# A change to a kernel

A Trainium2 kernel in Tile. Each change is traced through the code before it is run; then its result is given, and at the end why.

## The inputs

From the reference program:

~~~python
D_MODEL = 1024
BATCH = 1
SEQ = 1024
DEPTH = 1
GRID_W = 64
CTX_LEN = 256
MIX_WIDTH = D_MODEL
POOL_WIDTH = MIX_WIDTH // 2
N_POOL_GROUPS = 4
POOL_GROUP_DIM = POOL_WIDTH // N_POOL_GROUPS
POOL_WINDOWS = (2, 4, 8, 16)
ATTN_WIDTH = MIX_WIDTH - POOL_WIDTH
N_HEADS = 8
HEAD_DIM = ATTN_WIDTH // N_HEADS
NA_KH = 8
NA_KW = 16
NA_QB = 16
NA_KB = 32
NA_NCB = GRID_W // NA_QB
D_FF = 4 * D_MODEL
N_MOD = 6
EPS = 1e-6
kernel_name = 'hybrid_pool_natten_dit_block'
_drawn_inputs = setup_inputs
def setup_inputs(seed: int = 0) -> dict:
    key = jax.random.key(seed)
    ks = jax.random.split(key, 17)
    D = D_MODEL
    nrm = jax.random.normal
    return {
        'x': nrm(ks[0], (BATCH, SEQ, D), jnp.float32),
        'c': nrm(ks[1], (BATCH, D), jnp.float32),
        'ctx': nrm(ks[2], (BATCH, CTX_LEN, D), jnp.float32),
        'c_ctx': nrm(ks[3], (D,), jnp.float32),
        'w_mod': nrm(ks[4], (DEPTH, D, N_MOD * D), jnp.float32) * (0.5 * D ** -0.5),
        'b_mod': nrm(ks[5], (DEPTH, N_MOD * D), jnp.float32) * 0.02,
        'g_pre_mix': 1.0 + 0.1 * nrm(ks[6], (DEPTH, D), jnp.float32),
        'g_post_mix': 1.0 + 0.1 * nrm(ks[7], (DEPTH, D), jnp.float32),
        'g_pre_mlp': 1.0 + 0.1 * nrm(ks[8], (DEPTH, D), jnp.float32),
        'g_post_mlp': 1.0 + 0.1 * nrm(ks[9], (DEPTH, D), jnp.float32),
        'w_in': nrm(ks[10], (DEPTH, D, POOL_WIDTH + 3 * ATTN_WIDTH), jnp.float32) * D ** -0.5,
        'pool_w': nrm(ks[11], (DEPTH, N_POOL_GROUPS, POOL_GROUP_DIM, POOL_GROUP_DIM), jnp.float32) * POOL_GROUP_DIM ** -0.5,
        'pool_scale': 1.0 + 0.1 * nrm(ks[12], (DEPTH, POOL_WIDTH), jnp.float32),
        'rpb': 0.1 * nrm(ks[13], (DEPTH, N_HEADS, 2 * NA_KH - 1, 2 * NA_KW - 1), jnp.float32),
        'w_out': nrm(ks[14], (DEPTH, MIX_WIDTH, D), jnp.float32) * MIX_WIDTH ** -0.5,
        'w_mlp_in': nrm(ks[15], (DEPTH, D, D_FF), jnp.float32) * D ** -0.5,
        'w_mlp_out': nrm(ks[16], (DEPTH, D_FF, D), jnp.float32) * D_FF ** -0.5,
    }
def setup_inputs(seed=0):
    import zlib
    import numpy as np
    out = dict(_drawn_inputs(seed))
    spreads = {}
    factors = {'rpb': 8.0}
    for name, (base, spread) in spreads.items():
        noise = np.random.default_rng([zlib.crc32(name.encode()), seed]).standard_normal(out[name].shape)
        drawn = base * np.exp(spread * noise) if base else spread * noise
        out[name] = __import__('jax').numpy.asarray(drawn.astype(out[name].dtype))
    for name, factor in factors.items():
        out[name] = (out[name] * factor).astype(out[name].dtype)
    return out
~~~

## The kernel

This version passes the check below. Parts that the changes do not touch are left out, as marked.

~~~python
from contextlib import ExitStack, contextmanager
from itertools import chain, islice
import numpy as np
import concourse.bass as bass
import concourse.tile as tile
from concourse import mybir
from concourse.masks import make_identity
from concourse._compat import with_exitstack
F32 = mybir.dt.float32
F32R = mybir.dt.float32r
AF = mybir.ActivationFunctionType
ALU = mybir.AluOpType
PSUM = bass.MemoryType.PSUM
DRAM = bass.MemoryType.DRAM
P = 128
D = 1024
KT = D // P
SEQ = 1024
NT = SEQ // P
CTX = 256
GW = 64
NH = 8
HD = 64
# ... lines 24 to 28 left out
BIG = 3.0e38
QR, QC = 16, 8
NM = GW // QC
NLOC = 3 * P
NKEY = NLOC + CTX
# ... lines 34 to 65 left out
        of = w[:, :, :, :, q]
# ... lines 67 to 78 left out
def hybrid_block(ctx, tc, x, ctx_in, w_mod, mod_pages, w_u, b_mod, gp1, gp2, w_in, pool_w, rpb, w_out, w1, w2, vectors,
                 mask, edge, out):
    nc = tc.nc
    sub, mul, add = ALU.subtract, ALU.mult, ALU.add
    const = ctx.enter_context(tc.tile_pool(name="const", bufs=1))
    wraw = ctx.enter_context(tc.tile_pool(name="wraw", bufs=4))
    whl = ctx.enter_context(tc.tile_pool(name="whl", bufs=8))
# ... lines 86 to 90 left out
    def sm(name, n, bufs=1):
        return small.tile([P, n], F32, tag=name.split("_")[0], name=name, bufs=bufs)
# ... lines 93 to 108 left out
    tiles = lambda a: a.rearrange("(m p) d -> m p d", p=P)
# ... lines 110 to 117 left out
        nc.scalar.activation(junk, src, AF.Square, scale=D ** -0.5, accum_out=ms)
# ... lines 119 to 161 left out
    def add_to(to, more):
        nc.gpsimd.dma_start(to, more, accum_op=add)
# ... lines 164 to 171 left out
    def modulated(tmp, name, src, scale, shift, hi, lo, n, on_act=False, kept=None):
# ... lines 173 to 206 left out
    def mod_gate(name, acc, g, bank):
        nc.vector.tensor_tensor(acc[:, :256], mod_sums_of(name, acc, bank), g, mul)
# ... lines 209 to 217 left out
    ps_t = ctx.enter_context(tc.tile_pool(name="ps_t", bufs=2, space=PSUM))
    def lasting(name):
        return ps_t.tile([P, 512], F32, tag="T", name=name)
    sx = cst("sx", [P, KT])
    a2, s2 = cst("a2", [P, KT]), cst("s2", [P, KT])
    with tc.tile_pool(name="ps1", bufs=6, space=PSUM) as ps1, tc.tile_pool(name="tmp1", bufs=3) as tmp:
        def bank(name):
            if name[:2] == "pm" or name in ("pxt5", "pxb2", "pxb3", "pxb4", "pxb5", "pct2", "pct3"):
                return lasting(name)
            return ps1.tile([P, 512], F32, tag="mm", name=name)
# ... lines 228 to 281 left out
        def turned(to, n, k):
# ... lines 283 to 304 left out
        s1 = [cst(f"s1{v}", [P, KT]) for v in range(2)]
# ... lines 306 to 345 left out
        def latent_high(b, k, copy):
            h = hx[b][k] = page(f"hx{b}_{k}", F32R)
            src, scale, shift = xT[k][:, b * 512 : (b + 1) * 512], a1[0][:, k : k + 1], s1[0][:, k : k + 1]
# ... lines 349 to 359 left out
        def passes(b, js, k, n, of=None):
            if not pus[b]:
                pus[b] += [bank(f"pu{j}_{b}") for j in js]
            low, r = ((0, hx[b][k][:, :512]), (1, hx[b][k][:, :512]), (0, hx[b][k][:, 512:]))[n]
# ... lines 364 to 398 left out
        for _ in range(4):
# ... lines 400 to 518 left out
        pxb[1] = bank("pxb5")
# ... lines 520 to 569 left out
        def in_weights(name, raw, kk):
            return high_low(f"{name}{kk}", raw[kk], 1.0 if kk < 2 else -1.0)
        raw_k = [load(f"wk{kk}", pair(w_in, kk, 1024, 512)) for kk in range(KT // 2)]
# ... lines 573 to 577 left out
        def stored_sum(name, place, a, b):
            stored[name] = dram.tile([P, 4, 512], F32, tag=f"tok{name}", name=f"tok{name}")
            for i, (to, ai, bi) in enumerate(zip(quarter(place), quarter(a), quarter(b))):
                nc.vector.tensor_tensor(to, ai, bi, add)
                nc.sync.dma_start(stored[name][:, i], to)
# ... lines 583 to 592 left out
        def combined_more(n, block):
            for of in "KQ":
                add_to(combined[n, of], combined[block, of] if (block, of) in combined else weight_block(block, of))
# ... lines 596 to 601 left out
        for _ in stored_sum("S1", "A22", "A21", "A22"):
            pass
        for _ in stored_sum("S3", "A21", "A21", "A11"):
            pass
        combined_more("T1", "B11")
        sums = chain(stored_sum("S2", "A11", "A22", "A11"), stored_sum("S4", "A12", "A12", "A11"))
        for _ in islice(sums, 4):
            pass
        pus[1] += [bank(f"pu{j}_1") for j in (2, 3)]
        for k in range(2):
            some_sums(1, (2, 3), k)
        pct = [bank(f"pct{kk}") for kk in range(KT // 2)]
# ... lines 614 to 620 left out
        def context(k):
# ... lines 622 to 625 left out
            modulated(tmp, f"hc{k}", pct[k // 2][:, (k % 2) * 256 : (k % 2) * 256 + 256], a1[1][:, k : k + 1],
                      s1[1][:, k : k + 1], hi, lo, 256, on_act=True)
            hc.append((hi, lo, page_of[-1][:, o : o + 512]))
        page_of, raw_v = [], []
        for what, n in (("w", 0), ("c", 0), ("c", 1), ("s", 2), ("c", 2), ("c", 3), ("w", 1), ("c", 4), ("c", 5), ("w", 2),
# ... lines 631 to 636 left out
            else:
                for _ in islice(sums, n):
# ... lines 639 to 641 left out
        for _ in sums:
# ... lines 643 to 652 left out
        accs = {}
        kept_row = dram.tile([P, D], F32, tag="row", name="row")
        def mod_parts(name, c, n):
            accs[name] = mod_begin(name, c, page)
            yield
            for k in range(n):
                mod_add(accs[name], mod_part(name, c, k), sx, k)
                if name == "sh" and k == KT - 1:
                    nc.gpsimd.dma_start(kept_row, accs[name])
                yield
        def column_sums(name, acc, bank):
            nc.scalar.copy(acc[:, :256], mod_sums_of(name, acc, bank))
        def columns_of(name, to):
            nc.gpsimd.dma_start(to, gates[name].rearrange("o (k p) -> p (o k)", p=P))
        scale2 = cst("sc2", [P, KT])
        rest.append(mod_parts("sh", 3, KT))
        rest.append(mod_parts("sc", 4, KT // 2))
# ... lines 670 to 675 left out
        pwh, pwl = (tmp.tile([P, 512], F32R, tag=f"pw{n}", name=f"pw{n}", bufs=1) for n in "hl")
        dT = []
        def pooled(g, up):
            w = WINDOWS[g]
            lo, hi = w // 2, w - 1 - w // 2
            bufs = [page(f"sa{g}"), page(f"sb{g}")]
            cur, span, i = up, 1, 0
            while span < w:
                nxt = bufs[i % 2]
# ... lines 685 to 688 left out
            ed = tmp.tile([P, 16], F32, tag="ed", name=f"ed{g}", bufs=2)
# ... lines 690 to 697 left out
            dp = bufs[i % 2]
# ... lines 699 to 707 left out
        def difference(g):
            differences[g] = pooled(g, up[g]).rearrange("p (r m c) -> p m r c", r=QR, m=NM)
# ... lines 710 to 712 left out
        def context_keys(j, ks):
            if j not in pkc:
                pkc[j] = bank(f"pkc{j}")
            for k in ks:
                hi, lo = (wk(wgt, k, n, j * P, P) for n in range(2))
                products = [(pkc[j][:, :512], hi, hc[k][2]), (pkc[j][:, :CTX], lo, hc[k][0])]
                for n, (ps, w, h) in enumerate(products if k < KT - 1 else products[::-1]):
                    nc.tensor.matmul(ps, w, h, start=(k == 0 and n == 0), stop=(k == KT - 1 and n == 1))
        def context_kept(j):
            nc.scalar.copy(kc[:, j], pkc[j][:, :CTX])
# ... lines 723 to 731 left out
        for kk in range(KT // 2):
            wgt.append(in_weights("wv", raw_v, kk))
            if kk == 1:
# ... lines 735 to 739 left out
        mix = {n: [None] * 4 for n in ("A11", "A12", "A22", "S1", "S2", "S3", "S4")}
        def pool_out(g):
            y = pools[g] = page(f"y{g}")
            for b in range(2):
                ps = bank(f"py{g}_{b}")
# ... lines 745 to 747 left out
                nc.scalar.activation(y[:, b * 512 : (b + 1) * 512], ps, AF.Identity, scale=npcol[:, g : g + 1])
        def pool_mixed(g):
            mp = mix["A11"][g] = wraw.tile([P, 1024], F32R, tag="raw", name=f"mix0_{g}")
# ... lines 751 to 762 left out
        with tc.issue_after(last[ET.DVE]), tc.issue_after(last[ET.Activation]):
            for i in range(2):
                ps = bank(f"pvc{i}")
                token_group(ps, wgt, ctx_tok(i))
                nc.scalar.copy(vcp[:, i * 512 : (i + 1) * 512], ps)
# ... lines 768 to 774 left out
        rows_of = {n: [(hx[b][k][:, :512], hx[b][k][:, 512:]) for k in range(4 * kh, 4 * kh + 4)]
                   for n, b, kh in (("A11", 0, 0), ("A12", 0, 1), ("A22", 1, 1))}
        def token_raw(name):
            raw = [tmp.tile([P, 512], F32, tag="t", name=f"{name}r{i}", bufs=7) for i in range(4)]
# ... lines 779 to 794 left out
        def pair_split(i):
            n, of = pairs[i]
            scale = 1.0 if of == "K" else -HD ** -0.5
            weights[n, of] = high_low(f"w{of}{n}", raws.pop(i), scale if n == "B11" else -scale)
        rows = [("sc", 4, k) for k in range(4, KT)] + [("a", 2, k) for k in range(KT)]
        def row_load(i):
            raws[rows[i]] = mod_part(*rows[i])
        def row_sum(i):
            name, _, k = rows[i]
            if name not in accs:
                accs[name] = mod_begin(name, 2, page)
            mod_add(accs[name], raws.pop(rows[i]), sx, k)
        plan = ("ww", "wr", "wr", "wr", "r", "wr", "r", "wr", "r", "w", "", "wr", "", "wr", "r", "w", "r", "w", "", "w", "", "w")
        turns = {"w": iter([(pair_load, pair_split, i) for i in range(len(pairs))]),
                 "r": iter([(row_load, row_sum, i) for i in range(len(rows))])}
        ring = [next(turns[c]) for c in "".join(plan)]
        assert next(turns["r"], None) is None and next(turns["w"], None) is None
        loads, uses = iter(ring), iter(ring)
        def fetch(n=1):
            for get, _, i in islice(loads, n):
                get(i)
# ... lines 816 to 826 left out
        for n, m in enumerate((4, 5, 6, 7, 0, 1, 2, 3)):
            ps = bank(f"pv{m}")
            token_group(ps, wgt, lat_tok(m // 4, m % 4))
            nc.scalar.copy(vp[m // 2][:, (m % 2) * 512 : (m % 2) * 512 + 512], ps)
# ... lines 831 to 848 left out
            if n == 6:
# ... lines 850 to 852 left out
                sraw["S1"] = token_raw("S1")
        vb = [vp[m // 2][:, (m % 2) * 512 : (m % 2) * 512 + 512] for m in range(NM)]
        tabs, msk = [], []
        def mask_page():
            mskp = page("msk")[:, : 2 * NLOC]
            nc.sync.dma_start(mskp, mask)
            msk.append(mskp.rearrange("p (a i r c) -> p a i r c", a=2, i=3, r=QR))
        def tables(j):
            if j < 2:
                tabs.append([page(f"tab{j}{e}") for e in range(2)])
                for t in tabs[j]:
                    nc.gpsimd.memset(t[:, NLOC:NKEY], 0.0)
# ... lines 865 to 871 left out
            for e in range(2):
                uv = u[:, e, : QR * TC].rearrange("p (r c) -> p r c", c=TC)
                t = tabs[j % 2][e]
                for a, o in ((1, 0), (0, NKEY)):
# ... lines 876 to 882 left out
        def apart(src, hi, lo, pool):
# ... lines 884 to 886 left out
            (nc.scalar.copy if pool == "lo" else nc.gpsimd.tensor_copy)(hi, src)
# ... lines 888 to 890 left out
        def key_parts(j, b, spare=False, pool=False):
            if kparts[j] is None:
# ... lines 893 to 901 left out
        def result(of, j, b):
            if of == "K":
                if kT[j] is None:
                    kT[j] = page(f"kT{j}")
                return kT[j][:, b * 512 : (b + 1) * 512]
            if qT[j][b] is None:
# ... lines 908 to 911 left out
        operand = {"P1": ("A11", "B11"), "P2": ("A12", "B21"), "P6": ("S2", "T2"), "P5": ("S1", "T1"), "P3": ("S4", "B22"),
                   "P7": ("S3", "T3"), "P4": ("A22", "T4")}
        def kept_product(name, of, j, src):
# ... lines 915 to 917 left out
            if name == "P1":
                nc.scalar.copy(out(0, 1), src)
            elif name == "P2":
                nc.scalar.copy(out(0, 0), src)
# ... lines 922 to 927 left out
            elif name == "P7":
# ... lines 929 to 931 left out
        def half_product(name, of, j, banks):
            a, w = operand[name]
            seventh(banks[j], j, a, weights[w, of], name not in ("P2", "P3", "P4"))
        products = [(n, of) for n in ("P1", "P2", "P6", "P5", "P3") for of in "KQ"] + [("P7", "K"), ("P4", "K")]
        pool_order.__exit__(None, None, None)
        with in_order(ET.PE, ET.Pool, ET.Activation, ET.DVE, ET.SP) as pooling:
            banks = {of: [bank(f"p{of}{j}") for j in range(2)] for of in "KQ"}
            use(-1)
            for step, (n, of, j) in enumerate([(n, of, j) for n, of in products for j in range(2)]):
                half_product(n, of, j, banks[of])
                use(step)
                if step in (5, 9, 17):
                    name = {5: "S1", 9: "S4", 17: "S3"}[step]
                    parts = token_operand(name, sraw[name])
                if step in (5, 7, 9, 11, 17, 19):
                    next(parts)
                    next(parts)
                if step in (7, 11):
                    name = {7: "S4", 11: "S3"}[step]
                    sraw[name] = token_raw(name)
                if step == 14:
                    mask_page()
                if step == 20:
                    for _ in tables(0):
                        pass
                if step in (21, 22):
                    for g in range(2):
                        pool_mixed(2 * (step - 21) + g)
                kept_product(n, of, j, banks[of][j])
                if step == 10:
                    kcs += [page(f"kc{n}", F32R) for n in "hl"]
                    split(kcp, *kcs)
                if step == 22:
                    key_parts(0, 0, True)
    with (
        tc.tile_pool(name="ps_s", bufs=2, space=PSUM) as ps_s,
        tc.tile_pool(name="ps_o", bufs=1, space=PSUM) as ps_o,
        tc.tile_pool(name="att", bufs=1) as att,
# ... lines 970 to 976 stand in the diff
            j, m = units[i]
            inner = 0 < m < NM - 1
            n = NKEY if inner else 4 * P
            o = 1 if m == 0 else 0
            q = qparts[j, m // 4]
            ck = [a[:, j * CTX : (j + 1) * CTX] for a in kcs]
            cols = slice((m % 4) * P, (m % 4 + 1) * P)
            heads = [slice(e * HD, (e + 1) * HD) for e in range(2)]
            S = [ps_s.tile([P, 1024], F32, tag="S", name=f"S{j}_{m}_{e}") for e in range(2)]
            ts = slice((m - 1) * P, (m + 2) * P) if inner else slice((m + o - 1) * P, (m + o + 1) * P)
            local = [a[:, ts] for a in kparts[j]]
            parts = ((128, local), (512, ck)) if inner else ((0, ck), (256, local))
            for c0, k in parts:
                for n_q, n_k in ((0, 0), (0, 1), (1, 0)):
# ... lines 991 to 1015 stand in the diff
            sp = probs[i, e]
            nc.scalar.activation(sp, sp, AF.Exp, bias=least[i, e], scale=-1.0, accum_out=sums[i][:, e : e + 1])
        def share(i):
            ri = sm(f"ri_{i}", 2, 3)
            nc.vector.reciprocal(ri, sums[i])
            shares[i] = att.tile([P, P], F32, tag="ri", name=f"rb{i}", bufs=2)
# ... lines 1022 to 1030 stand in the diff
                for h, hs in enumerate(halves):
                    nc.tensor.transpose(to(h), src(hs), ident[hs, hs])
            both(lambda h: sides[h][:, :HD], lambda hs: shares[i][hs])
            for e in range(2 if inner else 0):
                both(lambda h: sides[h][:, (e + 1) * HD : (e + 2) * HD], lambda hs: probs[i, e][hs, 4 * P : 5 * P])
            for c in range(4):
                for e in range(2):
                    o = (4 * e + c) * HD
                    both(lambda h: t[h][:, o : o + HD], lambda hs: probs[i, e][hs, c * P : (c + 1) * P])
        def fifth_kept(i):
            n = (3 if 0 < units[i][1] < NM - 1 else 1) * HD
            fifths[i] = att.tile([P, 384], F32, tag="px", name=f"px{i}", bufs=4).rearrange("p (h t) -> p h t", h=2)
            for h in range(2):
                nc.scalar.copy(fifths[i][:, h, :n], sides[h][:, :n])
        def turn_kept(i, h, copy):
            if h == 0:
                turns[i] = page(f"pt{i}").rearrange("p (e i t) -> p e i t", e=2, i=4)
            copy(turns[i].rearrange("p e i t -> p (e i) t")[:, :, h * HD : (h + 1) * HD],
                 turned[i][h].rearrange("p (a t) -> p a t", a=8))
        def values(i):
            j, m = units[i]
            vc = [vcp[:, 0:512], vcp[:, 512:1024]]
            if 0 < m < NM - 1:
                vs = vb[m - 1 : m + 2] + vc
            else:
                o = 1 if m == 0 else 0
                vs = vc + vb[m + o - 1 : m + o + 1]
            cols = slice((i % 2) * P, (i % 2 + 1) * P)
            for c, v in enumerate(vs):
                for e in range(2):
                    f = (2 * j + e) * HD
                    nc.tensor.matmul(pa[e * HD : (e + 1) * HD, cols], v[:, f : f + HD],
                                     turns[i][:, e, c] if c < 4 else fifths[i][:, :, (e + 1) * HD : (e + 2) * HD],
                                     start=(c == 0), stop=(c == len(vs) - 1))
        def weighed(i):
            j, m = units[i]
            if m == 0:
                heads[j] = page(f"f{j}")
            to = heads[j].rearrange("p (m h t) -> p m h t", h=2, t=HD)[:, m, ::-1, ::-1]
            nc.vector.tensor_tensor(to, pa[:, (i % 2) * P : (i % 2 + 1) * P].rearrange("p (h t) -> p h t", h=2),
                                    fifths[i][:, :, :HD], mul)
# ... lines 1072 to 1078 stand in the diff
                apart(src, hi, lo, True)
                return
            nc.scalar.copy(hi, src)
            lows.append(lambda: nc.vector.tensor_tensor(lo, src, hi.bitcast(F32), sub))
        def low():
            while lows:
                lows.pop(0)()
        def mixed_split(j, pool=False):
            mp = mix["A12"][j] = page(f"mix0_{4 + j}", F32R)
            high(heads[j][:, :512], mp[:, :512], mp[:, 512:], pool)
        def weight_split(n, pool=False):
            kk, cs = kks[n // 2], slice(n % 2 * 512, n % 2 * 512 + 512)
            if n % 2 == 0:
                wo[kk] = [whl.tile([P, 1024], F32R, tag="hl", name=f"wo0_{kk}{x}") for x in "hl"]
            hi, lo = wo[kk]
            high(raw_o[0, kk][:, cs], hi[:, cs], lo[:, cs], pool)
        def weight_load(h, kk):
            raw_o[h, kk] = page(f"wor{h}_{kk}")
            nc.sync.dma_start(raw_o[h, kk].rearrange("p (a f) -> p a f", a=2), pair(w_out, kk, h * 512, 512))
        ssm = [sm(f"ssm{h}", NT) for h in range(2)]
        mp1 = {}
        def out_sums(ps, a, w, t, begin):
            for k in range(4):
                mp = mix[a][k]
                three(ps, mp[:, t * P : (t + 1) * P], mp[:, 512 + t * P : 512 + (t + 1) * P],
                      wk(w, k, 0, 0, 512), wk(w, k, 1, 0, 512), begin and k == 0, k == 3, more=not begin)
# ... lines 1105 to 1110 left out
        def out_operand(name, k, src):
            mp = mix[name][k] = page(f"{name}_{k}", F32R)
            split(src, mp[:, :512], mp[:, 512:])
        def halves_of(name):
            both = [page(f"{name}{i}") for i in range(2)]
            return [both[t // 2][:, (t % 2) * 512 : (t % 2) * 512 + 512] for t in range(4)]
        both = [page(f"ss{i}") for i in range(2)]
        sa2 = [both[k // 2][:, (k % 2) * 512 : (k % 2) * 512 + 512] for k in range(4)]
        s3, s1a = [p[:, :512] for p in pools], [p[:, 512:] for p in pools]
        def out_load(name, row, col, pool=None):
            raw = page(name) if pool is None else pool.tile([P, 1024], F32, tag="raw", name=name)
            nc.sync.dma_start(halved(raw), out_block(row, col))
            return raw
        halved = lambda t: t.rearrange("p (a f) -> p a f", a=2)
        out_block = lambda kk, col: pair(w_out, kk, col * 512, 512)
        first_pool = in_order(ET.Pool)
        first_pool.__enter__()
        last_queries = [bank(f"pqv{j}") for j in range(2)]
        with in_order(ET.PE, ET.Activation, ET.DVE, ET.SP) as projected:
            def last_query(n, j):
                half_product(n, "Q", j, last_queries)
                kept_product(n, "Q", j, last_queries[j])
            query_parts(0, 0, True)
            key_parts(0, 1)
            query_parts(1, 0, True, True)
            with tc.issue_after(pooling[ET.Pool]):
# ... lines 1137 to 1143 stand in the diff
            table = [None] + [tables(j) for j in (1, 2, 3)]
            built = lambda j: next(table[j])
            out_of = lambda n: mod_out(n, accs[n])
            jobs = {0: [(built, 1), (key_parts, 1, 0), (key_parts, 1, 1)], 1: [(built, 1)], 2: [(built, 1)], 3: [(built, 1)],
                    4: [(built, 1)], 5: [(out_of, "a")], 6: [(out_of, "sc")], 7: [(query_parts, 1, 1, True, True)],
                    8: [(mixed_split, 0, True)], 9: [(built, 2), (out_of, "sh")],
                    10: [(columns_of, "sc", scale2), (built, 2)], 12: [(columns_of, "sh", s2), (built, 2)],
                    13: [(built, 2), (built, 2)], 14: [(query_parts, 3, 0, False, True)],
                    16: [(mixed_split, 1, True)], 17: [(query_parts, 2, 1, True, True)],
                    18: [(built, 3), (key_parts, 3, 0, False, True)], 20: [(built, 3), (built, 3)],
# ... lines 1154 to 1175 stand in the diff
                    mod_gate("a", accs["a"], gain, rest_of_bank)
                    accs["sh"] = page("accsh2")
                    nc.sync.dma_start(accs["sh"], kept_row)
                if i == 5:
                    column_sums("sc", accs["sc"], rest_of_bank)
                if i == 8:
                    column_sums("sh", accs["sh"], rest_of_bank)
                if i in (5, 6):
# ... lines 1184 to 1236 stand in the diff
            t2 = [out_load(f"to2_{kk}w", kk, 1, wraw) for kk in (2, 3)]
            t4 = [out_load(f"to4_{kk}w", kk, 0, wraw) for kk in (2, 3)]
            for i in range(2):
                add_to(t2[i], t1[i])
            add_to(heads[3][:, :512], sa2[3])
            for i in range(2):
                add_to(halved(t3[i]), out_block(i, 1))
            for i in range(2):
                add_to(t4[i], t2[i])
            first_pool.__exit__(None, None, None)
            wt1 = [high_low(f"to1_{t}", t1[t]) for t in range(2)]
            junk = lambda t: att.tile([P, NKEY], F32, tag="sp", name=f"jo0_{t}", bufs=6)[:, :512]
            out_operand("S2", 0, sa2[0])
            out_kept(0, 0, x[0], junk(0))
            out_operand("S2", 1, sa2[1])
            out_operand("S1", 3, s1a[3])
            out_kept(0, 1, x[1], junk(1))
            out_operand("S2", 2, sa2[2])
            out_operand("S2", 3, sa2[3])
            for t in (2, 3):
                out_kept(0, t, x[t], junk(t))
    with tc.tile_pool(name="ps2", bufs=6, space=PSUM) as ps2:
      def bank(name):
          if (name[:3] in ("phv", "pyi") or name in ("poz_0", "poz_1") or name[:2] == "px" and name[-2:] in ("_3", "_7")
                  or name in ("pyy_3", "pyv_3", "pyz_3")):
              return lasting(name)
          return ps2.tile([P, 512], F32, tag="mm", name=name)
      with ExitStack() as tmp2:
        tmp = tmp2.enter_context(tc.tile_pool(name="tmp2", bufs=4))
        out_weights = lambda name, raw: [high_low(f"{name}_{i}", r) for i, r in enumerate(raw)]
        def out_junk(h, t):
            return tmp.tile([P, 512], F32, tag="t", name=f"jo{h}_{t}")
        def out_less(h, t, a, b):
            c = tmp.tile([P, 512], F32, tag="z", name=f"co{h}_{t}", bufs=7)
# ... lines 1271 to 1279 left out
        def out_bank_sums(name, a, w):
            ps = [bank(f"{name}_{t}") for t in range(4)]
            for t in range(4):
                out_sums(ps[t], a, w, t, True)
# ... lines 1284 to 1297 left out
        def row_squared(t):
            root[t] = sm(f"sx_{t}", 1, 4)
# ... lines 1300 to 1306 left out
        s5, u2 = halves_of("so5_"), s1
        with tc.issue_after(projected[ET.DVE]), tc.issue_after(projected[ET.Activation]), in_order(ET.Activation, ET.DVE) as added:
            z = out_bank_sums("poz", "S1", wt1)
            wt2 = out_weights("to2", t2)
            y = out_bank_sums("poy", "S2", wt2)
            for k in range(4):
                out_operand("S4", k, heads[k][:, :512])
                if k == 1:
                    nc.scalar.copy(s5[0], z[0])
            for k in range(4):
                out_operand("S3", k, s3[k])
                if k < 3:
                    nc.scalar.copy(s5[k + 1], z[k + 1])
            wb22 = out_weights("bo22", b22)
            for t in range(4):
                out_operand("A22", t, heads[t][:, 512:])
                nc.vector.tensor_tensor(u2[t], y[t], u2[t], add)
                nc.vector.tensor_tensor(s5[t], u2[t], s5[t], sub)
            wt3 = out_weights("to3", t3)
            for t in range(4):
                row_load(t)
                out_sums(z[t], "S4", wb22, t, False)
# ... lines 1329 to 1357 left out
        less_a2, less_s2 = sm("na2", 8), sm("ns2", 8)
# ... lines 1359 to 1364 left out
        def transposed(kp):
            pts = []
            for o in range(2):
                k = 2 * kp + o
                pt = bank(f"px0_{k}")
# ... lines 1370 to 1373 left out
        def normal_pair(kp, pts):
            f = page(f"nf0_{kp}")
            a, d = a2, s2
            for o, pt in enumerate(pts):
                k = 2 * kp + o
                nc.scalar.activation(f[:, o * 512 : (o + 1) * 512], pt, AF.Identity, bias=d[:, k : k + 1],
                                     scale=a[:, k : k + 1])
            return f
        def side_pair(b, kp):
            pts = [bank(f"px{b}_{2 * kp + h}") for h in range(2)]
            for o in range(2):
                ks = slice((2 * kp + o) * P, (2 * kp + o + 1) * P)
                for i in range(4):
                    at = (4 * o + i) * HD
                    for h in range(2):
                        hs = slice(h * HD, (h + 1) * HD)
                        nc.tensor.transpose(pts[h][:, at : at + HD], mp1[4 * b + i][hs, ks], ident[hs, hs])
            return pts
        def normal_sides(b, kp, pts, on_dve):
# ... lines 1393 to 1395 left out
            for h in range(2):
                for o in range(2):
                    k = 2 * kp + o
                    to, pt = by_side[:, o, h], pts[h][:, o * 256 : (o + 1) * 256].rearrange("p (i t) -> p i t", i=4)
                    if h == on_dve:
                        nc.vector.tensor_scalar(to, pt, a[:, k : k + 1], d[:, k : k + 1], mul, add)
                    else:
                        nc.scalar.activation(to, pt, AF.Identity, bias=d[:, k : k + 1], scale=a[:, k : k + 1])
# ... lines 1404 to 1417 left out
        def last_product():
            for t in range(2):
                out_sums(v[t], "A22", wt4, t, False)
# ... lines 1421 to 1426 left out
            out_sums(v[2], "A22", wt4, 2, False)
# ... lines 1428 to 1432 left out
            out_sums(v[3], "A22", wt4, 3, False)
# ... lines 1434 to 1480 left out
        def second_steps(b12, b22):
            b21 = [plain[0, 2 + kp] for kp in range(2)]
            t1, t2 = [[page(f"t{i}_{kp}") for kp in range(2)] for i in (1, 2)]
            source = {"T1": t1, "T2": t2, "T3": b12, "T4": b21, "B22": b22}
            def combined(kp):
                nc.vector.tensor_tensor(t1[kp], b12[kp], plain[0, kp], add)
                add_to(b12[kp], b22[kp])
                nc.vector.tensor_tensor(t2[kp], b22[kp], t1[kp], add)
                add_to(b21[kp], t2[kp])
# ... lines 1490 to 1499 left out
        hidd = {n: [dram.tile([P, 1024], F32, tag=f"hd{n}_{g}", name=f"hd{n}_{g}") for g in range(NPAIR // 2)]
                for n in ("A11", "A12", "A22", "S1", "S2", "S3")}
        hidq = [dram.tile([P, 4, 1024], F32, tag=f"hq{h}", name=f"hq{h}") for h in range(2)]
        s1d = [dram.tile([P, 512], F32, tag=f"s1_{p}", name=f"s1_{p}") for p in range(SPILLED)]
        NG = NPAIR // 2
        blocks = lambda v: v.rearrange("p (a f) -> p a f", a=4)
        def weight_parts(p, which):
            if which == ("A11", "A12"):
# ... lines 1508 to 1517 left out
            for n in which:
                if n == "S2":
                    combined("S1", a[1, 0], a[1, 1], add)
                    combined("S2", made["S1"], a[0, 0], sub)
# ... lines 1522 to 1525 left out
                k = {"A11": (0, 0), "A12": (0, 1), "A22": (1, 1)}.get(n)
# ... lines 1527 to 1535 left out
        def part(name):
            return tmp.tile([P, 512], F32, tag="z", name=name, bufs=7)
# ... lines 1538 to 1549 left out
        def defer(f, *args):
            if fixed:
                later.append(lambda: f(*args))
            else:
                f(*args)
        def keep(name, p, src):
            nc.scalar.dma_start(kept(name, p), src)
        def early_sequence():
            for p in range(0, EARLY, 2):
                both = [weight_parts(q, ("A11", "A12")) for q in (p, p + 1) if q < EARLY]
# ... lines 1560 to 1562 left out
        def sequence():
            for p in range(NPAIR):
                yield from weight_parts(p, ("S2", "S1", "S3", "S4", "A22") if p < EARLY else
                                        ("A11", "S2", "S1", "S3", "A12", "S4", "A22"))
        coming_parts, ready = chain(early_sequence(), sequence()), []
        def more():
            ready.extend(islice(coming_parts, 1))
# ... lines 1570 to 1573 left out
        def first_kept(p, x):
            if p in (EARLY - 2, EARLY - 1):
                o = (p - EARLY + 2) * 512
                s1 = two_sums[:, o : o + 512]
            else:
                s1 = part(f"s1_{p}")
            nc.scalar.copy(s1, x)
            if p < SPILLED:
                nc.scalar.dma_start(s1d[p], s1)
            return s1
        def first_sum(p):
            x = bank(f"phx{p}")
            step(x, "B11", True)
            return x, first_kept(p, x)
        def second_kept(p, x):
            r11 = part(f"r11_{p}")
            if p < 4:
                nc.scalar.activation(r11, x, AF.Relu)
                def square():
                    nc.vector.tensor_tensor(r11, r11, r11, mul)
                    behind.append(lambda: keep("A11", p, r11))
                behind.append(square)
            else:
                squared(x, r11)
                defer(keep, "A11", p, r11)
# ... lines 1599 to 1602 left out
        def combine_hidden(p, r11, r21, r22, sa, sb):
# ... lines 1604 to 1606 left out
            defer(keep, "S1", p, sa[:, :512])
# ... lines 1608 to 1616 left out
        def block_pair(p, ahead, final=False):
            sa, sb = page(f"sa{p}"), page(f"sb{p}")
            if p < EARLY:
                s1, r11 = early[p], sb[:, 512:]
                nc.sync.dma_start(r11, kept("A11", p))
            else:
                x, s1 = first_sum(p)
            if p < SPILLED:
                u2 = s1 = spilled.pop()
            else:
                u2 = part(f"u2_{p}")
            y = bank(f"phy{p}")
            step(y, "T2", True)
            nc.vector.tensor_tensor(u2, y, s1, add)
            z = bank(f"phz{p}")
            step(z, "T1", True)
            c22 = part(f"c22_{p}")
            nc.scalar.copy(c22, z)
            ahead()
            v = bank(f"phv{p}")
# ... lines 1637 to 1673 left out
        t1, t2 = {}, {}
# ... lines 1675 to 1683 left out
        def hidden(name, g, early=False):
            if early:
                r = wraw.tile([P, 1024], F32, tag="raw", name=f"hr{name}_{g}")
            else:
                r = tmp.tile([P, 1024], F32, tag="h", name=f"hr{name}_{g}", bufs=4)
            nc.sync.dma_start(r, hidd[name][g])
            return split_pages(f"hh{name}_{g}", r)
        def operands(name, g, made=None):
            made = made or high_low
            if name == "P1":
                t1[g] = columns(page(f"b11_{g}"), 0, 0, g)
# ... lines 1695 to 1699 left out
            if name == "P6":
                b12, b22 = wcols("b12", 0, 1, g), wcols("b22", 1, 1, g)
# ... lines 1702 to 1722 left out
        INNER = ("M1", "M5", "M6", "M4", "M2", "M3", "M7")
        kept_raw, combine = {}, nc.vector.tensor_tensor
        def inner_raw(name, left, r, c, h, at=None):
            if at is None:
                at = tmp.tile([P, 1024], F32, tag="h", name=name, bufs=4) if left else wraw.tile([P, 1024], F32, tag="raw", name=name)
# ... lines 1728 to 1759 left out
        inner = iter([(n, h) for n in INNER for h in range(2)])
# ... lines 1761 to 1774 left out
        with tc.issue_after(added[ET.DVE]), tc.issue_after(added[ET.Activation]), in_order(ET.Activation, ET.DVE) as first_part:
            last_product()
            stepwise.append(True)
            between, xs, ending = row_steps(), {}, None
# ... lines 1779 to 1809 left out
        with tc.issue_after(first[ET.PE]), in_order(ET.PE, ET.Activation, ET.DVE, ET.SP):
            block_pair(NPAIR - 1, prepare, final=True)
            tmp2.close()
            tmp = tmp2.enter_context(tc.tile_pool(name="tmp3", bufs=4))
            def four(name):
                return [bank(f"{name}_{t}") for t in range(4)]
            def halves(name):
                both = [page(f"{name}{i}") for i in range(2)]
                return [both[t // 2][:, (t % 2) * 512 : (t % 2) * 512 + 512] for t in range(4)]
# ... lines 1819 to 1900 left out
            for name, g in items[: items.index(("P6", 0))]:
                if name in INNER:
                    inner_group(name, g)
                elif name == "P1":
                    if g == 1:
                        gain = mod_gain(gp2, page("gpb")[:, :256], nc.gpsimd)
# ... lines 1907 to 1910 left out
                    if g == NG - 1:
                        s1 = halves("s1")
# ... lines 1913 to 1959 left out
            late = [made["P4", g] for g in range(NG // 2, NG)]
# ... lines 1961 to 1983 left out
def kernel(x, c, ctx, c_ctx, w_mod, b_mod, g_pre_mix, g_post_mix, g_pre_mlp, g_post_mlp,
# ... lines 1985 to 2001 left out
    args = [nc.dram_tensor(f"in_{n}", a.shape, mybir.dt.from_np(a.dtype), kind="ExternalInput").ap()
            for n, a in ins.items()]
    args.append(nc.dram_tensor("out_0", (SEQ, D), F32, kind="ExternalOutput").ap())
# ... lines 2005 to 2008 left out
~~~

## The check

Each version is built for the chip and then run in the instruction-level simulator with its race detector on. The run must end, and the outputs must be finite and agree with the reference within bounds. A version can fail by a data race, a semaphore race, a deadlock, NaN or inf, wrong values, a read of memory that it has not written, or a refusal by the build. The simulator fills memory that was never written with NaN and refuses most reads of bytes that still belong to an earlier tile. Tile gives a tile its slot at its first write; tiles of one tag take their slots in the order in which the code first writes them, while other ready work may be reordered; a deadlock over slots is found when the kernel is built.

## Change 1, to the kernel above

~~~diff
--- before.py
+++ after.py
@@ -970,7 +970,7 @@
     ):
         bank = lasting
         units = [(j, m) for j in range(4) for m in range(NM)]
-        probs, least, sums, shares, turns, turned, fifths, heads = {}, {}, {}, {}, {}, {}, {}, {}
+        probs, least, sums, shares, turns, turned, fifths, heads, scored = {}, {}, {}, {}, {}, {}, {}, {}, {}
         pa, pz = (ps_o.tile([P, 512], F32, tag=n, name=n) for n in ("pa", "pz"))
         sides = (pa[:, 256:448], pz[:, :192])
         def scores(i):
@@ -991,25 +991,29 @@
                     for e, hs in enumerate(heads):
                         nc.tensor.matmul(S[e][:, c0 : c0 + k[0].shape[1]], q[n_q][hs, cols], k[n_k][hs],
                                          start=(n_q + n_k == 0), stop=(n_q == 1))
+            scored[i] = S
+        def biased(i, e):
+            j, m = units[i]
+            inner = 0 < m < NM - 1
+            n, o, S = NKEY if inner else 4 * P, 1 if m == 0 else 0, scored[i]
             halves = lambda a: a.rearrange("p (a b) -> p a b", a=2)
-            for e in range(2):
-                t = tabs[j % 2][e]
-                sp = att.tile([P, NKEY], F32, tag="sp", name=f"sp{j}_{m}_{e}", bufs=6)[:, :n]
-                if inner:
-                    s, bt, to = S[e][:, 128:768], t[:, :NKEY], sp
+            t = tabs[j % 2][e]
+            sp = att.tile([P, NKEY], F32, tag="sp", name=f"sp{j}_{m}_{e}", bufs=6)[:, :n]
+            if inner:
+                s, bt, to = S[e][:, 128:768], t[:, :NKEY], sp
+            else:
+                s, to = halves(S[e][:, 0:512]), halves(sp)
+                if o:
+                    bt = halves(t[:, 2 * P : 8 * P])[:, :, P:]
                 else:
-                    s, to = halves(S[e][:, 0:512]), halves(sp)
-                    if o:
-                        bt = halves(t[:, 2 * P : 8 * P])[:, :, P:]
-                    else:
-                        bt = halves(t[:, NLOC : NLOC + 512])
-                nm = sm(f"nm_{i}_{e}", 1, 6)
-                nc.vector.tensor_tensor_reduce(out=to, in0=s, in1=bt, scale=1.0, scalar=BIG, op0=add, op1=ALU.min,
-                                               accum_out=nm)
-                probs[i, e] = sp
-                least[i, e] = nm
-                if e == 0 and i > 0:
-                    share(i - 1)
+                    bt = halves(t[:, NLOC : NLOC + 512])
+            nm = sm(f"nm_{i}_{e}", 1, 6)
+            nc.vector.tensor_tensor_reduce(out=to, in0=s, in1=bt, scale=1.0, scalar=BIG, op0=add, op1=ALU.min,
+                                           accum_out=nm)
+            probs[i, e] = sp
+            least[i, e] = nm
+            if e == 0 and i > 0:
+                share(i - 1)
         def exps(i, e):
             if e == 0:
                 sums[i] = sm(f"su_{i}", 2, 4)
@@ -1022,9 +1026,10 @@
             (nc.gpsimd if i < N - 1 else nc.vector).tensor_copy(
                 shares[i].rearrange("p (e t) -> p e t", e=2),
                 ri.rearrange("p (e o) -> p e o", o=1).to_broadcast([P, 2, HD]))
-        def turn(i):
+        def turn(i, t=None):
             inner = 0 < units[i][1] < NM - 1
-            t = [bank(f"T{i}_{h}") for h in range(2)]
+            if t is None:
+                t = [bank(f"T{i}_{h}") for h in range(2)]
             turned[i] = t
             halves = [slice(h * HD, (h + 1) * HD) for h in range(2)]
             def both(to, src):
@@ -1072,7 +1077,7 @@
         N = len(units)
         kks = (0, 1, 2, 3)
         raw_o, wo = {}, {}
-        LOADS, HALVES = (16, 20, 26, 28), (None, None, None, None, 32, 33, 33, 34)
+        LOADS = (16, 20, 26, 28)
         lows = []
         def high(src, hi, lo, pool=False):
             if pool:
@@ -1137,7 +1142,7 @@
                 for k in range(4):
                     add_to(s3[k], s1a[k])
             last_query("P7", 0)
-            last_query("P7", 1)
+            fillers = {0: ("P7", 1), 1: ("P4", 0), 2: ("P4", 1)}
             def right_added(j):
                 add_to(s1a[j], heads[j][:, 512:])
                 add_to(sa2[j], heads[j][:, 512:])
@@ -1154,22 +1159,14 @@
                     21: [(built, 3), (built, 3)], 22: [(key_parts, 3, 1, False, True)], 24: [(mixed_split, 2, True)],
                     25: [(query_parts, 3, 1, False, True)], 26: [(weight_split, 0, True)], 28: [(weight_split, 1, True)],
                     29: [(weight_split, 2, True)], 30: [(weight_split, 3, True)]}
-            for i in range(N + 4):
+            rest_of_bank = lambda name: pz[:, 256:]
+            for i in range(N):
                 if i in LOADS:
                     weight_load(0, kks[LOADS.index(i)])
-                if i == N:
-                    t1 = [out_load(f"to1_{kk}w", kk, 1) for kk in (0, 1)]
-                    b22 = [out_load(f"bo22_{kk}w", kk, 1) for kk in (2, 3)]
-                    t3 = [out_load(f"to3_{kk}w", kk, 1) for kk in (2, 3)]
-                    for to, kk in zip(t1, (0, 1)):
-                        add_to(halved(to), out_block(kk, 0))
                 if i == N - 2:
                     G1 = gate_page("a")
                 if i > 3:
                     weighed(i - 4)
-                    if i > N and i % 8 == 3:
-                        right_added(i // 8 - 1)
-                rest_of_bank = lambda name: pz[:, 256:]
                 if i == 0:
                     gain = mod_gain(gp1, att.tile([P, 256], F32, tag="gp", name="gpa"), nc.sync)
                 if i == 4:
@@ -1184,53 +1181,84 @@
                     for k in (2 * i - 10, 2 * i - 9):
                         nc.sync.dma_start(sa2[k], s3[k])
                 low()
-                if i == N:
-                    mixed_split(3)
-                for n, at in enumerate(HALVES):
-                    if at == i:
-                        weight_split(n)
-                if i < N:
-                    scores(i)
-                    if 8 < i and i % 8 == 3:
-                        right_added(i // 8 - 1)
-                    if 8 < i and i % 8 == 7:
-                        add_to(heads[i // 8 - 1][:, :512], sa2[i // 8 - 1])
-                    for f, *args in jobs.get(i, ()):
-                        f(*args)
-                else:
-                    t = i - N
-                    if t == 0:
-                        x, s1 = [], halves_of("so1_")
-                    if t % 2 == 0:
-                        xs = ps_s.tile([P, 1024], F32, tag="S", name=f"pox{t}")
-                        x += [xs[:, :512], xs[:, 512:]]
-                    out_sums(x[t], "A11", wo, t, True)
-                    nc.scalar.copy(s1[t], x[t])
-                if 1 < i <= N + 1:
+                scores(i)
+                biased(i, 0)
+                if i < N - 1:
+                    biased(i, 1)
+                if 8 < i and i % 8 == 3:
+                    right_added(i // 8 - 1)
+                if 8 < i and i % 8 == 7:
+                    add_to(heads[i // 8 - 1][:, :512], sa2[i // 8 - 1])
+                for f, *args in jobs.get(i, ()):
+                    f(*args)
+                if i > 1:
                     turn(i - 2)
                     fifth_kept(i - 2)
-                if i < N:
-                    exps(i, 0)
-                if 1 < i <= N + 1:
+                if i == N - 1:
                     turn_kept(i - 2, 0, nc.scalar.copy)
-                if i < N:
-                    exps(i, 1)
+                    turn_kept(i - 2, 1, nc.vector.tensor_copy)
+                    biased(i, 1)
+                exps(i, 0)
+                if 1 < i < N - 1:
+                    turn_kept(i - 2, 0, nc.scalar.copy)
+                exps(i, 1)
                 if i == 0:
                     key_parts(2, 0, True, "lo")
                     key_parts(2, 1, True, "lo")
                     query_parts(2, 0, False, "lo")
-                if 1 < i <= N + 1:
+                if 1 < i < N - 1:
                     turn_kept(i - 2, 1, nc.vector.tensor_copy)
-                if i < 2:
-                    last_query("P4", i)
-                if i == N:
-                    share(i - 1)
-                if 2 < i <= N + 2:
+                if i in fillers:
+                    last_query(*fillers[i])
+                if i > 2:
                     values(i - 3)
                 if i == 1:
                     query_parts(0, 1)
-                if i > N:
-                    out_operand("S1", i - N - 1, s1a[i - N - 1])
+            values(N - 3)
+            x, s1 = [], halves_of("so1_")
+            def first_sums(t):
+                if t % 2 == 0:
+                    xs = ps_s.tile([P, 1024], F32, tag="S", name=f"pox{t}")
+                    x.extend([xs[:, :512], xs[:, 512:]])
+                out_sums(x[t], "A11", wo, t, True)
+                nc.scalar.copy(s1[t], x[t])
+            t1 = [out_load(f"to1_{kk}w", kk, 1) for kk in (0, 1)]
+            b22 = [out_load(f"bo22_{kk}w", kk, 1) for kk in (2, 3)]
+            t3 = [out_load(f"to3_{kk}w", kk, 1) for kk in (2, 3)]
+            for to, kk in zip(t1, (0, 1)):
+                add_to(halved(to), out_block(kk, 0))
+            weighed(N - 4)
+            low()
+            mixed_split(3)
+            weight_split(4)
+            share(N - 1)
+            first_sums(0)
+            weighed(N - 3)
+            low()
+            turn(N - 2)
+            fifth_kept(N - 2)
+            late = ps_s.tile([P, 1024], F32, tag="S", name="Tlate")
+            turn(N - 1, [late[:, :512], late[:, 512:]])
+            turn_kept(N - 2, 0, nc.scalar.copy)
+            turn_kept(N - 2, 1, nc.vector.tensor_copy)
+            fifth_kept(N - 1)
+            turn_kept(N - 1, 0, nc.scalar.copy)
+            turn_kept(N - 1, 1, nc.vector.tensor_copy)
+            weight_split(5)
+            weight_split(6)
+            first_sums(1)
+            low()
+            out_operand("S1", 0, s1a[0])
+            for i in (N - 2, N - 1):
+                values(i)
+                weighed(i)
+            right_added(3)
+            weight_split(7)
+            first_sums(2)
+            low()
+            out_operand("S1", 1, s1a[1])
+            first_sums(3)
+            out_operand("S1", 2, s1a[2])
             low()
             for t in range(4):
                 out_sums(x[t], "A12", [wo[2], wo[3]], t, False)
~~~

### Trace

1. Hunks in order.
   - Setup: adds a dict `scored`; `scores(i)` stores its two `S` tiles there.
   - `biased(i, e)`: the former loop body per head; takes one `sp` (bufs 6) and one `nm` slot, and calls `share(i - 1)` when e is 0.
   - `turn(i, t=None)`: may be given its two targets instead of taking two tag `T` banks.
   - `HALVES` is dropped; `LOADS` is kept.
   - `last_query("P7", 1)` moves into the loop through `fillers = {0: ("P7", 1), 1: ("P4", 0), 2: ("P4", 1)}`; `last_query("P4", i)` for i < 2 goes.
   - Loop: runs to N = 32 instead of N + 4; bias order changes at i = 31.
   - Tail written out by hand: `pox0`, `Tlate` and `pox2` in tag `S`, splits, last turns, values, weighed.

2. `scored` and `biased`. The recomputed `n, o, S` match those of `scores`: inner gives NKEY = 640 columns read at 128:768, the others 512. `share(i - 1)` needs `sums[i - 1]`, made by `exps(i - 1, 0)` one trip earlier. At i = 0 it is skipped. Both reads of `S` in a trip come before the next `scores`, at i = 31 as well, so tag `S` is never asked for a third live tile in the loop. Each head's add and minimum still reads one PSUM input and one SBUF table. This part holds.

3. PSUM total. `ps_s` is 2 x [P,1024] F32 = 4 banks, `ps_o` has `pa` and `pz` = 2 banks, `ps_t` has bufs=2 = 2 banks. That is all 8 banks that the Trainium skill's PSUM page gives per partition. Nothing is added, and tag `T` has exactly two slots.

4. Who uses tag `T` here? `bank = lasting`, and `lasting` is `ps_t.tile([P, 512], F32, tag="T", name=name)`. `last_queries = [bank(f"pqv{j}") for j in range(2)]` makes two such tiles, and `turn(i)` in the loop makes two more, `T{i}_0` and `T{i}_1`. In the code before, P7 for j = 0, 1 precedes the loop, and P4 for j = 0, 1 runs at i = 0 and 1. Both `pqv` tiles are therefore finished before `turn(0)` at i = 2. Is that still so?

5. Run the new order by hand.
   - Before the loop: `last_query("P7", 0)` writes `pqv0`; it takes a first slot.
   - i = 0: no turn; the filler `("P7", 1)` writes `pqv1`; it takes the second slot. Both are now held.
   - i = 1: no turn, since `if i > 1` fails; the filler `("P4", 0)` calls `half_product`, which uses `banks[j]` = `pqv0`, then `kept_product` reads it. That is the last access to `pqv0`, and its slot can go.
   - i = 2: `scores(2)`, `biased(2, 0)`, `biased(2, 1)`, then `turn(0)`. Its `t` is `T0_0` and `T0_1`. After the `sides` transposes, the loop over c and e calls `both`, which transposes into `t[0]` and then `t[1]`. `T0_0` can take the slot of `pqv0`. `T0_1` needs a second slot, and only the one of `pqv1` exists.
   - Later in the same trip: `if i in fillers: last_query(*fillers[i])` is `("P4", 1)`, which writes and reads `pqv1`. The slot of `pqv1` is released only after these accesses.

6. Could P4 for j = 1 run first and free the slot? Its matmuls and the transposes of `turn(0)` are both on TensorE. The whole loop lies inside `in_order(ET.PE, ET.Activation, ET.DVE, ET.SP) as projected`; its body is left out, but it names PE as an engine kept in written order, and the transposes are written first. So the transpose into `T0_1` waits for the slot of `pqv1`, and the P4 matmuls into `pqv1` wait behind that transpose. The cycle is closed by slots plus program order.

7. Could `pqv1` be a different bank, or P4 for j = 1 a different tile? `last_query` passes `last_queries` and `half_product` indexes `banks[j]`, so j = 1 is `pqv1`. It is the same tile object written at i = 0, with no second `tile()` call between. The third argument `name not in ("P2", "P3", "P4")` is also false for P4, which fits a product that continues the contents left by P7. The tile cannot be given up early. `turn(0)` has no `t` argument in the loop, so the new escape into a `ps_s` tile does not apply; only the tail uses it for N - 1.

8. The consumers of the moved queries. `query_parts(0, 1)` is called at the end of trip 1, after `("P4", 0)`; `query_parts(1, 1, ...)` is at trip 7, after trip 2. No reader printed there comes ahead of its fillers, so the move raises only the slot question.

9. Tail, tag `S`. Does `pox2` meet the same trouble? `pox0` stays live past the later `out_sums(x[t], "A12", ...)`, but `Tlate` is read for the last time by `turn_kept(N - 1, 1, ...)`, written before `first_sums(2)`. A free-pool slot then exists for `pox2`. Two live tiles, no cycle.

10. Tail, `sides` and `pa`. `fifth_kept(N - 2)` reads `pa[:, 256:448]` and `pz[:, :192]` before `turn(N - 1)` overwrites them, and tile dependencies hold that order. `weighed(N - 4)` and `weighed(N - 3)` come before `values(N - 2)` and `values(N - 1)`, which reuse their column halves. `wo[2]` and `wo[3]` are made by `weight_split(4)` to `(7)` before the "A12" sums, with a `low()` in between. `right_added(3)` follows `weighed(N - 1)`, so `heads[3]` is whole.

11. Weighing. The tail looks sound. The fault is at trip 2: three live tiles are demanded of a two-slot tag, with the third's first write placed on PE ahead of the last use of the tile it must replace. It depends on no timing; the scheduler is expected to run out of ready instructions when building. The one unseen support is the body of `in_order`; if it did not keep the engines it names in written order, the P4 work could be moved up and the build could go through. The forecast is a deadlock over the slots of tag `T`.

Verdict before the run: it deadlocks (chance of passing: 6 in 100).

### Result

The version deadlocked.

~~~text
DeadlockException: Deadlock detected!
Tile T0_1_2263 (needed by I-2267, InstMatmult from kernel.py::1037) is waiting for a slot of tag 'T' of pool 'ps_t' (bufs=2); all of that tag's slots are held by T0_0_2262, pqv1_2100.
If the tiles on a line above must be live at the same time, raise bufs= for their tag or give some of them another tag.
  line 2033, in kernel: with tile.TileContext(nc) as tc:
~~~

## Trying a fix

Steps 5 and 6 found this fault. The message's `T0_1` is the second bank of `turn(0)` at trip 2; holders `T0_0` and `pqv1` fill `bufs=2`. `pqv1` needs its ("P4", 1) filler, written later on PE; this repair places that filler before the turn.

~~~diff
--- before.py
+++ after.py
@@ -1192,4 +1192,6 @@
                 for f, *args in jobs.get(i, ()):
                     f(*args)
+                if i in fillers:
+                    last_query(*fillers[i])
                 if i > 1:
                     turn(i - 2)
@@ -1209,6 +1211,4 @@
                 if 1 < i < N - 1:
                     turn_kept(i - 2, 1, nc.vector.tensor_copy)
-                if i in fillers:
-                    last_query(*fillers[i])
                 if i > 2:
                     values(i - 3)
~~~

At trip 2 both `pqv` tiles have had their last access before `T0_0` and `T0_1` are first written, so tag `T` never needs three live tiles. The fillers stay one per trip, P7 still precedes P4 for each j, and `query_parts(0, 1)` still follows ("P4", 0). No tile is added. The main risk is a second fault in the rewritten tail, likely over page slots whose count is not printed. Chance of passing: 85 in 100.

The patched version passed the check.

The run confirms that the build finds slots for tag `T` and that the rewritten tail passes too; the patched version was not run on a chip. The patch cures the fault. It gives up the filler's place behind `turn(0)` in trip 2, and moves the trip 0 and 1 fillers ahead of `exps`, which the fault did not require. The end of trip 1 was another place for ("P4", 1).

## Why change 1 failed

A tile gets its slot at its first write, and the slot is free again only after the last access to the tile that held it. Where one engine keeps written order, the accesses to the old tile on that engine must be written before the first write on it that needs the slot. Before the change, `last_query("P4", i)` ran for `i < 2`, so both `pqv` tiles were finished before the first `turn` at i = 2.

On a chip. The build stops while the instructions are being ordered, so no program exists and nothing reaches a chip.

The trace in hindsight. Steps 5 and 6 decided it and hold. Step 6 rested on the unprinted body of `in_order`, as step 11 said; the deadlock fits its reading that TensorE keeps written order.

One detail is false: step 7 calls `name not in ("P2", "P3", "P4")` the third argument, but in `seventh(banks[j], j, a, weights[w, of], name not in ("P2", "P3", "P4"))` it is the fifth. Its reading of that flag also rested on the unprinted body of `seventh`. The conclusion that P4 continues in the same tile does not depend on the count.

The failing build stopped too early to settle the tail checks of steps 9 and 10. The patch leaves the tail as the change wrote it, and the patched version built and passed the check.

To carry over. When a change delays the last use of a tile in a two-slot tag, run the first trips by hand and check that this use is written before the first write of the tile that must take its slot, above all where an engine keeps written order.
